# A change to a kernel

A Trainium2 kernel in Tile. Each change is traced through the code before it is run; then its result is given, and at the end why.

## The inputs

From the reference program:

~~~python
D_MODEL = 1024
BATCH = 1
SEQ = 512
DEPTH = 1
PLE_DIM = 256
D_FF = 4 * D_MODEL
EPS = 1e-6
RET_HEADS = 4
RET_DK = 128
RET_DV = 256
RET_CHUNK = 128
RET_QK = RET_HEADS * RET_DK
RET_V = RET_HEADS * RET_DV
ATT_PATTERNS = ((128, 1), (512, 4), (2048, 16))
N_GROUPS = len(ATT_PATTERNS)
ATT_HEADS = 4
ATT_HD = 128
ATT_W = ATT_HEADS * ATT_HD
ROPE_THETA = 10000.0
N_BRANCH = 2
IN_SIZES = (RET_QK, RET_QK, RET_V, RET_V,
            N_GROUPS * ATT_W, N_GROUPS * ATT_W, N_GROUPS * ATT_W,
            N_BRANCH * D_MODEL)
D_IN = int(sum(IN_SIZES))
IN_OFFSETS = tuple(int(o) for o in np.cumsum(IN_SIZES)[:-1])
kernel_name = "hybrid_gated_retention_dilated_attn_block"
_drawn_inputs = setup_inputs
def setup_inputs(seed: int = 0) -> dict:
    key = jax.random.key(seed)
    ks = jax.random.split(key, 20)
    f32 = jnp.float32
    def nrm(k, shape, scale):
        return jax.random.normal(k, shape, f32) * scale
    def gain(k, shape):
        return 1.0 + 0.02 * jax.random.normal(k, shape, f32)
    return {
        "x": nrm(ks[0], (BATCH, SEQ, D_MODEL), 1.0),
        "p": nrm(ks[1], (DEPTH, BATCH, SEQ, PLE_DIM), 1.0),
        "w_in": nrm(ks[2], (DEPTH, D_MODEL, D_IN), D_MODEL ** -0.5),
        "b_gate": nrm(ks[3], (DEPTH, N_BRANCH * D_MODEL), 0.01),
        "g_mix": gain(ks[4], (DEPTH, D_MODEL)),
        "q_gain": gain(ks[5], (DEPTH, N_GROUPS, ATT_HD)),
        "k_gain": gain(ks[6], (DEPTH, N_GROUPS, ATT_HD)),
        "ret_gn": gain(ks[7], (DEPTH, RET_V)),
        "w_ret_out": nrm(ks[8], (DEPTH, RET_V, D_MODEL), RET_V ** -0.5),
        "w_att_out": nrm(ks[9], (DEPTH, ATT_W, D_MODEL), ATT_W ** -0.5),
        "w_o": nrm(ks[10], (DEPTH, D_MODEL, D_MODEL), D_MODEL ** -0.5),
        "g_mlp": gain(ks[11], (DEPTH, D_MODEL)),
        "w_up": nrm(ks[12], (DEPTH, D_MODEL, D_FF), D_MODEL ** -0.5),
        "w_down": nrm(ks[13], (DEPTH, D_FF, D_MODEL), D_FF ** -0.5),
        "g_ple": gain(ks[14], (DEPTH, D_MODEL)),
        "w_ple_proj": nrm(ks[15], (DEPTH, PLE_DIM, D_MODEL), PLE_DIM ** -0.5),
        "w_ple_gate": nrm(ks[16], (DEPTH, D_MODEL, D_MODEL), D_MODEL ** -0.5),
    }
def setup_inputs(seed=0):
    import zlib
    import numpy as np
    out = dict(_drawn_inputs(seed))
    spreads = {}
    factors = {'b_gate': 28.29,
     'g_mix': 4.202,
     'q_gain': 39.781,
     'k_gain': 39.525,
     'ret_gn': 21.755,
     'g_mlp': 12.223,
     'g_ple': 200.0,
     'p': 8.0,
     'w_ple_proj': 8.0,
     'w_ple_gate': 8.0}
    for name, (base, spread) in spreads.items():
        noise = np.random.default_rng([zlib.crc32(name.encode()), seed]).standard_normal(out[name].shape)
        drawn = base * np.exp(spread * noise) if base else spread * noise
        out[name] = __import__('jax').numpy.asarray(drawn.astype(out[name].dtype))
    for name, factor in factors.items():
        out[name] = (out[name] * factor).astype(out[name].dtype)
    return out
~~~

## The kernel

This version passes the check below. Parts that the changes do not touch are left out, as marked.

~~~python
from contextlib import ExitStack
import numpy as np
import concourse.bacc as bacc
import concourse.bass as bass
import concourse.tile as tile
from concourse import mybir
from concourse.bass_utils import run_bass_kernel_spmd
from concourse.masks import make_identity
F32 = mybir.dt.float32
F32R = mybir.dt.float32r
AF = mybir.ActivationFunctionType
ALU = mybir.AluOpType
AX = mybir.AxisListType
P = 128
S = 512
D = 1024
NT = S // P
KD = D // P
DFF = 4 * D
NF = DFF // 512
H = 4
HD = 128
NG = 3
DIL = 4
EPS = 1e-6
SCALE = HD ** -0.5
NEG = -3.0e38
WARM = 10
GG = (2, 4)
RQ, RK, RV, RG = 0, 512, 1024, 2048
AQ, AK, AV = 3072, 4608, 6144
GR, GA = 7680, 8704
def shape_constants():
    f = np.float32
    pos = np.arange(S, dtype=f)
    lin = np.arange(64, dtype=f) * f(1 / 63)
    ret = (1 / (10000.0 ** lin.astype(np.float64)).astype(f)).astype(f)
    rope = np.power(10000.0, (-np.arange(0, HD, 2, dtype=f) / f(HD)).astype(np.float64)).astype(f)
    cst = np.zeros((2, S, 2, HD), f)
    for n, fr in enumerate((rope, ret)):
        ang = (pos[:, None] * fr[None]).astype(np.float64)
        c, s = np.cos(ang).astype(f), np.sin(ang).astype(f)
        cst[n, :, 0] = np.concatenate([c, c], 1)
        cst[n, :, 1] = np.concatenate([-s, s], 1)
    i, j = np.arange(P)[:, None], np.arange(P)[None]
    mask = np.full((P, 4 * P), NEG, f)
    mask[:, 0:P][j >= i] = 0.0
    mask[:, P : 2 * P][j <= i] = 0.0
    mask[:, 2 * P : 3 * P][j <= i] = 0.0
    mask[:, 3 * P :][(j <= i) & ((i - j) % 4 == 0)] = 0.0
    log_g = np.log1p(-np.exp2(-5.0 - np.arange(H, dtype=np.float64)))
    dec = np.zeros((P, 2 * H + 1, P), f)
    for h in range(H):
        dec[:, h] = np.where(i <= j, np.exp(log_g[h] * np.maximum(j - i, 0)) * HD ** -0.5, 0.0)
        dec[:, H + h] = np.exp(log_g[h] * (j + 1))
        dec[:, 2 * H, h] = np.exp(log_g[h] * (P - 1 - i[:, 0])) * HD ** -0.5
    return {"c_rot": cst.reshape(2 * S, 2 * HD), "c_mask": mask, "c_dec": dec.reshape(P, -1)}
CHUNK_DECAY = [float(np.exp(P * np.log1p(-np.exp2(-5.0 - h)))) for h in range(H)]
def R(ap):
    return ap.bitcast(F32R)
class Block:
    def __init__(self, ctx, tc, a):
        self.tc, self.nc, self.a = tc, tc.nc, a
        pool = lambda n, b, **k: ctx.enter_context(tc.tile_pool(name=n, bufs=b, **k))
        self.const = pool("const", 1)
        self.wraw = pool("wraw", 6)
# ... lines 67 to 69 left out
        self.tabp = pool("tabp", 4)
        self.sm = pool("sm", 8)
        self.psg = pool("psg", 4, space=bass.MemoryType.PSUM)
        self.psa = pool("psa", 4, space=bass.MemoryType.PSUM)
        self.dram = pool("dram", 1, space=bass.MemoryType.DRAM)
# ... lines 75 to 78 left out
        self.done = set()
        self.pinned = False
        self.hook = None
        self.plan, self.raws, self.loaded, self.used = [], [], [], 0
    def later(self, lag, fn, key=None):
        self.queue.append((self.clock + lag, fn, key))
    def pop(self, i):
        _, fn, key = self.queue.pop(i)
        fn()
        if key is not None:
            self.done.add(key)
    def tick(self):
        self.clock += 1
        for i, (ready, _, _) in enumerate(self.queue):
            if ready <= self.clock:
                self.pop(i)
                return
    def force(self, key):
        while key not in self.done:
            self.pop(0)
    def nm(self, s):
        self.n += 1
        return f"{s}{self.n}"
    def big(self, s="b"):
        return self.bigp.tile([P, 4, 512], F32, tag="big", name=self.nm(s))
    def tmp(self, s="t"):
        return self.tmpp.tile([P, 512], F32, tag="tmp", name=self.nm(s))
    def small(self, w, s="s"):
        return self.sm.tile([P, w], F32, tag=f"sm{w}", name=self.nm(s))
    def bank(self, s="pa"):
        return self.psa.tile([P, 512], F32, tag="psa", name=self.nm(s))
    def gbank(self, s="pg"):
        return self.psg.tile([P, 512], F32, tag="psg", name=self.nm(s))
    def evac(self, out, in_, scale=None):
# ... lines 113 to 119 left out
    AHEAD = 2
    def plan_rows(self, w, c0, nk, r0=0):
        for u in range(nk // 2):
            self.plan.append((w[r0 + 256 * u : r0 + 256 * (u + 1), c0 : c0 + 512], None))
    def plan_seven(self, w, r0):
# ... lines 125 to 136 left out
        for u in range(2):
            self.plan.append(((q(0, 0, u), q(0, 1, u)), None))
    def plan_cols(self, w, c0, nk):
        for u in range(nk // 4):
            self.plan.append((w[512 * u : 512 * (u + 1), c0 : c0 + 256], None))
    def fetch(self, n):
        while len(self.raws) < min(len(self.plan), n):
            src, g0 = self.plan[len(self.raws)]
            add = None
            if isinstance(src, tuple):
                src, add = src[0], src[1:]
            if src is None:
                self.raws.append((self.raws[add[0]][0], add[1]))
                continue
            raw = self.wraw.tile([P, 1024], F32, tag="raw", name=self.nm("raw"))
            k = src.shape[0] // P
            raw = raw.rearrange("p (k n) -> p k n", k=k)
            rows = lambda v: v.rearrange("(k p) n -> p k n", p=P)
            self.nc.sync.dma_start(raw, rows(src))
            if add is not None:
                g0 = self.wraw.tile([P, 1024], F32, tag="raw", name=self.nm("raw2")).rearrange("p (k n) -> p k n", k=k)
                self.nc.sync.dma_start(g0, rows(add[0]))
            self.raws.append((raw, g0))
    def ahead(self, n):
        while len(self.loaded) < min(len(self.plan), self.used + n):
            i = len(self.loaded)
            self.fetch(i + 1)
            raw, g0 = self.raws[i]
            src = self.plan[i][0]
            if isinstance(src, tuple) and src[0] is None:
                self.nc.vector.tensor_tensor(raw, raw, self.raws[g0][0], op=ALU.subtract)
                g0 = None
            elif isinstance(src, tuple):
                self.nc.vector.tensor_tensor(raw, raw, g0, op=ALU.add)
                g0 = None
            self.loaded.append(self.split_unit(raw, g0))
    def units(self, n):
        self.ahead(n + (0 if self.pinned else self.AHEAD))
        out = self.loaded[self.used : self.used + n]
        self.used += n
        return out
    def split_unit(self, raw, g0):
        nc = self.nc
        k = raw.shape[1]
        hi = self.wsp.tile([P, 1024], F32, tag="whi", name=self.nm("whi")).rearrange("p (k n) -> p k n", k=k)
        lo = self.wsp.tile([P, 1024], F32, tag="wlo", name=self.nm("wlo")).rearrange("p (k n) -> p k n", k=k)
        if g0 is None:
            for i in range(k) if self.pinned else [slice(0, k)]:
                if self.hook is not None:
                    self.hook(i)
                self.pin(nc.scalar.activation(R(hi[:, i]), raw[:, i], AF.Copy))
                nc.vector.tensor_tensor(R(lo[:, i]), raw[:, i], hi[:, i], op=ALU.subtract)
        else:
            for i in range(k):
                g = self.gcol[:, g0 + i : g0 + i + 1]
                self.pin(nc.scalar.activation(R(hi[:, i]), raw[:, i], AF.Copy, scale=g))
                nc.vector.scalar_tensor_tensor(R(lo[:, i]), raw[:, i], g, hi[:, i], op0=ALU.mult, op1=ALU.subtract)
        return R(hi), R(lo)
    def cols_gemm_halves(self, act, nk, consume, need):
        banks = [self.gbank() for _ in range(4)]
        nu = nk // 4
        us = self.units(2 * nu)
        for half in range(2):
# ... lines 200 to 202 left out
            for n in range(4):
# ... lines 204 to 211 left out
                if half == 1:
                    consume(n, banks[n])
    def mm3(self, ps, sh, sl, mh, ml, first, last, more=False):
        t = self.nc.tensor
        t.matmul(ps, sh, mh, start=first, stop=False, skip_group_check=more)
        t.matmul(ps, sh, ml, start=False, stop=False, skip_group_check=more)
        t.matmul(ps, sl, mh, start=False, stop=last, skip_group_check=more)
    def rows_gemm(self, act, nk, consume, perm=False, group=2, need=None, halves=False):
        banks = [None] * NT
        nu = nk // 2
        for u0 in range(0, nu, group):
            us = self.units(min(group, nu - u0))
            for t in range(NT):
                if need is not None:
                    need(t)
                if u0 == 0:
                    banks[t] = self.gbank()
                cols = [slice(0, 512)] if not (halves and t == NT - 1) else [slice(0, 256), slice(256, 512)]
                for c in cols:
                    if c.start:
                        banks[t] = self.gbank()
                    for u, (wh, wl) in enumerate(us):
                        for k in range(2):
                            kk = 2 * (u0 + u) + k
                            sh, sl = self.stat(act, kk, t, perm)
                            self.mm3(banks[t][:, c], sh, sl, wh[:, k, c], wl[:, k, c], kk == 0, kk == nk - 1)
                        if u0 + u < nu - 1:
                            self.tick()
                    if u0 + len(us) == nu:
                        if len(cols) > 1:
                            consume(t, banks[t], c)
                        else:
                            consume(t, banks[t])
                        self.tick()
# ... lines 246 to 251 left out
    def cols_gemm(self, act, nk, consume):
        banks = [self.gbank(), self.gbank()]
        nu = nk // 4
        us = self.units(nu)
        for n in range(2):
            for u, (wh, wl) in enumerate(us):
                for k in range(4):
# ... lines 259 to 265 left out
                    if k % 2:
                        self.tick()
    def pin(self, ins):
        if self.pinned:
            self.tc.keep_in_program_order(ins)
    def rstd(self, ss, w, count):
        v, r = self.small(w, "v"), self.small(w, "r")
        self.nc.vector.tensor_scalar(v, ss, 1.0 / count, EPS, op0=ALU.mult, op1=ALU.add)
        self.nc.gpsimd.tensor_tensor(r, v, self.mhalf[:, :w], op=ALU.pow)
        return r
    def split_T(self, src, t, gcol, c, dst):
        nc = self.nc
        for part in src:
            n = part.shape[1] // P
            ps = self.bank("pt")
            for k in range(n):
                nc.tensor.transpose(ps[:, k * P : (k + 1) * P], part[:, k * P : (k + 1) * P], self.ident)
            for k in range(n):
                if gcol is None:
                    break
                i, o = ps[:, k * P : (k + 1) * P], slice(t * P, (t + 1) * P)
                kk = c + k
                g = gcol(kk)
                hi, lo = dst[0][kk // 4][:, kk % 4, o], dst[1][kk // 4][:, kk % 4, o]
                nc.scalar.activation(R(hi), i, AF.Copy, scale=g)
                nc.vector.scalar_tensor_tensor(R(lo), i, g, hi, op0=ALU.mult, op1=ALU.subtract)
            if gcol is None:
                pv = ps.rearrange("p (k t) -> p k t", k=4)
                hi, lo = (d[c // 4][:, :, t * P : (t + 1) * P] for d in dst)
                self.pin(nc.scalar.activation(R(hi), pv, AF.Copy))
                nc.vector.tensor_tensor(R(lo), pv, hi, op=ALU.subtract)
            c += n
    def norm_T(self, x, t, goff, dst, key, lag):
        nc = self.nc
        ss = self.small(2, "ss")
        for h in range(2):
            j = self.tmp("j")
            self.pin(nc.scalar.activation(j, x[:, h * 512 : (h + 1) * 512], AF.Square, accum_out=ss[:, h : h + 1]))
        s1 = self.small(1, "s1")
        nc.vector.tensor_tensor(s1, ss[:, 0:1], ss[:, 1:2], op=ALU.add)
        r = self.rstd(s1, 1, D)
        for h in range(2):
            y = self.tmp("y")
            nc.vector.tensor_scalar(y, x[:, h * 512 : (h + 1) * 512], r, None, op0=ALU.mult)
            gain = None if goff is None else lambda k: self.gcol[:, goff + k : goff + k + 1]
            self.later(lag, lambda y=y, h=h: self.split_T([y], t, gain, 4 * h, dst), (key, t, h))
    def new_act(self, nbig, s):
        return ([self.big(s + "h") for _ in range(nbig)], [self.big(s + "l") for _ in range(nbig)])
    def setup(self):
        nc, a = self.nc, self.a
        self.gcol = self.const.tile([P, 48], F32, name="gcol")
        nc.sync.dma_start(self.gcol, a["vec_cols"])
        xr = [self.big("xr") for _ in range(2)]
        self.x_cols = [xr[k // 4][:, k % 4] for k in range(KD)]
        for u in range(KD // 2):
            src, _ = self.plan[u]
            raw = self.wraw.tile([P, 1024], F32, tag="raw", name=self.nm("raw")).rearrange("p (k n) -> p k n", k=2)
            for k in range(2):
                c = slice((2 * u + k) * P, (2 * u + k + 1) * P)
                nc.sync.dma_start(self.x_cols[2 * u + k], a["x_cols"][c])
                nc.sync.dma_start(raw[:, k], src[k * P : (k + 1) * P])
            self.raws.append((raw, None))
        self.x_tiles = []
        xb = [self.big("x") for _ in range(2)]
        for t in range(NT):
            v = xb[t // 2].rearrange("p (t c) n -> p t (c n)", t=2)[:, t % 2]
            nc.sync.dma_start(v, a["x"][0, t * P : (t + 1) * P])
            self.x_tiles.append(v)
        self.ident = self.const.tile([P, P], F32, name="ident")
        make_identity(nc, self.ident)
        warm = self.tmp("warm")
        nc.vector.memset(warm, 0.0)
        wb, wps = warm.bitcast(mybir.dt.bfloat16), self.bank("warm")
        for _ in range(WARM):
            nc.tensor.matmul(wps, wb[:, :P], wb[:, :512], start=True, stop=True)
        self.mhalf = self.const.tile([P, H], F32, name="mhalf")
        nc.gpsimd.memset(self.mhalf, -0.5)
    def load_tables(self):
# ... lines 344 to 349 left out
        mg = self.big("mg")
        self.mask = mg[:, 0]
        nc.sync.dma_start(self.mask, a["c_mask"])
        gv = mg.rearrange("p a b -> p (a b)")[:, 512:].rearrange("p (n w) -> p n w", n=4)
        for n, name in enumerate(("q_gain", "k_gain")):
            g = a[name][0]
            nc.sync.dma_start(gv[:, 2 * n], bass.AP(tensor=g.tensor, offset=g.offset, ap=[[0, P], [1, NG * HD]]))
            for half in range(2):
                nc.sync.dma_start(
                    gv[:, 2 * n + 1].rearrange("p (g e) -> p g e", g=NG)[:, :, half * 64 : half * 64 + 64],
                    bass.AP(tensor=g.tensor, offset=g.offset + 64 * (1 - half), ap=[[0, P], [HD, NG], [1, 64]]))
        self.gains = gv
    def first_panel(self, consume):
        nc = self.nc
# ... lines 364 to 370 left out
        self.pinned = True
# ... lines 372 to 375 left out
        self.pinned = False
        banks = [self.gbank() for _ in range(NT)]
        def part(t, k):
            wh, wl = us[k // 2]
            sh, sl = self.stat(self.hT, k, t, False)
            self.mm3(banks[t], sh, sl, wh[:, k % 2], wl[:, k % 2], k == 0, k == KD - 1)
        for k in range(KD // 2):
            for t in range(NT):
                part(t, k)
        self.token_factors()
        for t in range(NT):
            for k in range(KD // 2, KD):
                part(t, k)
            consume(t, banks[t])
            self.ahead(1 + t // 2)
            self.tick()
    def embed(self):
        nc = self.nc
        pT = self.big("pT")
        raw = self.big("praw")[:, 0:2]
        nc.sync.dma_start(raw, self.a["p_cols"].rearrange("(k p) t -> p k t", p=P))
        hi, lo = pT[:, 0:2], pT[:, 2:4]
        nc.scalar.activation(R(hi), raw, AF.Copy)
        nc.vector.tensor_tensor(R(lo), raw, hi, op=ALU.subtract)
        self.pp_dram = self.dram.tile([S, D], F32, name="pp_dram", tag="pp_dram")
        for half in range(2):
            def store(t, ps):
                o = self.tmp("pp")
                self.evac(o, ps)
                nc.sync.dma_start(self.pp_dram[t * P : (t + 1) * P, 512 * half : 512 * (half + 1)], o)
            self.rows_gemm(([hi], [lo]), 2, store)
    def token_factors(self):
        nc = self.nc
        ss = self.small(NT, "ss")
        for t in range(NT):
            j = self.big("j").rearrange("p a b -> p (a b)")[:, :D] if t == 0 else j
            nc.scalar.activation(j, self.x_tiles[t], AF.Square, accum_out=ss[:, t : t + 1])
        v = self.small(NT, "v")
        self.r = self.const.tile([P, NT], F32, name="r")
        nc.vector.tensor_scalar(v, ss, 1.0 / D, EPS, op0=ALU.mult, op1=ALU.add)
        nc.gpsimd.tensor_tensor(self.r, v, self.mhalf[:, :NT], op=ALU.pow)
        d = self.dram.tile([S, 1], F32, name="r_dram", tag="r_dram")
        nc.sync.dma_start(d.rearrange("(t p) c -> p (t c)", p=P), self.r)
        self.r_perm = self.const.tile([P, NT], F32, name="r_perm")
        nc.sync.dma_start(self.r_perm, d.rearrange("(l r) c -> l (r c)", r=DIL))
    def spread_factors(self):
        ps = self.bank("pc")
        for t in range(NT):
            self.nc.tensor.transpose(ps[:, t * P : (t + 1) * P], self.r[:, t : t + 1].to_broadcast([P, P]), self.ident)
        self.r_free = self.tabp.tile([P, S], F32, tag="tab", name="r_free")
        self.nc.scalar.activation(self.r_free, ps, AF.Copy)
    def rotate(self, zn, C, Sn):
        nc = self.nc
        t1, t2, o = self.tmp("ro"), self.tmp("ro"), self.tmp("ro")
        v4 = lambda ap: ap.rearrange("p (h e) -> p h e", h=H)
        bc = lambda ap, w: ap.unsqueeze(1).to_broadcast([P, H, w])
        nc.vector.tensor_tensor(v4(t1), v4(zn), bc(C, HD), op=ALU.mult)
        for half in range(2):
            o0, i0 = half * 64, 64 - half * 64
            nc.vector.tensor_tensor(v4(t2)[:, :, o0 : o0 + 64], v4(zn)[:, :, i0 : i0 + 64],
                                    bc(Sn[:, o0 : o0 + 64], 64), op=ALU.mult)
        nc.vector.tensor_tensor(o, t1, t2, op=ALU.add)
        return o
    def heads_T(self, rots, perm, lag):
        out = self.big("hT")
        def head(h):
# ... lines 442 to 451 left out
    def tables(self, g, n):
        C = self.tabp.tile([P, NT, HD], F32, tag="tab", name=self.nm("C"))
        Sn = self.tabp.tile([P, NT, HD], F32, tag="tab", name=self.nm("S"))
# ... lines 455 to 459 left out
    def att_proj(self, g, n):
        nc = self.nc
        lazy = g == 0 and n == 0
        tabs = [] if lazy else [self.tables(g, n)]
        rots = []
        def consume(t, ps):
            ss = self.small(H, "ss")
            j = self.tmp("j")
            zn = self.tmp("zn")
            nc.scalar.activation(zn, ps, AF.Copy, scale=self.r[:, t : t + 1])
            ps = zn
            for h in range(H):
                c = slice(h * HD, (h + 1) * HD)
                nc.scalar.activation(j[:, c], ps[:, c], AF.Square, accum_out=ss[:, h : h + 1])
            r = self.rstd(ss, H, HD)
            nc.vector.tensor_tensor(zn.rearrange("p (h e) -> p h e", h=H), zn.rearrange("p (h e) -> p h e", h=H),
                                    r.unsqueeze(2).to_broadcast([P, H, HD]), op=ALU.mult)
            if not tabs:
                tabs.append(self.tables(g, n))
            C, Sn = tabs[0]
            rots.append(self.rotate(zn, C[:, t], Sn[:, t]))
        if lazy:
            self.first_panel(consume)
        else:
            self.rows_gemm(self.hT, KD, consume)
        return self.heads_T(rots, g > 0, 12)
    def v_proj(self, perm):
        v = self.big("v")
        r = self.r_perm if perm else self.r
        self.rows_gemm(self.hT, KD, lambda t, ps: self.evac(v[:, t], ps, r[:, t : t + 1]), perm=perm)
        return v
# ... lines 491 to 504 left out
    def transpose4(self, e):
        ps = self.bank("pe")
        for k in range(4):
            self.nc.tensor.transpose(ps[:, k * P : (k + 1) * P], e[:, k * P : (k + 1) * P], self.ident)
        pT = self.tmp("pT")
        self.evac(pT, ps)
        return pT
    def attention(self, g):
        nc = self.nc
        qT = self.att_proj(g, 0)
        kT = self.att_proj(g, 1)
        v = self.v_proj(g > 0)
        oT = self.big("oT")
        st = self.const.tile([P, NT, 2, H], F32, name=f"st{g}")
        def scores(r):
# ... lines 520 to 559 left out
    def to_strided(self, st):
        nc = self.nc
        d = self.dram.tile([S, 2 * H], F32, name="st_dram", tag="st_dram")
        nc.sync.dma_start(d.rearrange("(a u) c -> u a c", u=P), st.rearrange("p a k h -> p a (k h)"))
        out = self.const.tile([P, NT, 2, H], F32, name="st0p")
        nc.sync.dma_start(out.rearrange("p r k h -> p (r k h)"), d.rearrange("(l r) c -> l (r c)", r=DIL))
        return out
    def merge(self, groups, oh, ol):
        nc = self.nc
        groups[0] = (groups[0][0], self.to_strided(groups[0][1]))
        t3 = lambda s: self.sm.tile([P, NT, H], F32, tag="sm16", name=self.nm(s))
# ... lines 571 to 591 left out
        cs = []
        for g in range(NG):
            c = t3("c")
            nc.vector.tensor_tensor(c, es[g], inv, op=ALU.mult)
            cs.append(c)
        accs = [None] * H
        nat = lambda ap: ap.rearrange("p (l r) -> p r l", r=DIL)
        def weigh(h, g):
            self.force(("att", g, NT - 1))
            ps = self.bank("pc")
            for r in range(DIL):
                nc.tensor.transpose(ps[:, r * P : (r + 1) * P],
                                    cs[g][:, r, h : h + 1].to_broadcast([P, P]), self.ident)
            t = self.tmp("mt")
            nc.vector.tensor_tensor(t, groups[g][0][:, h], ps, op=ALU.mult)
            if g == 0:
                accs[h] = t
                return
            n = self.tmp("mt")
            nc.vector.tensor_tensor(n, accs[h], t, op=ALU.add)
            accs[h] = n
            if g == NG - 1:
                av = n.rearrange("p (r l) -> p r l", r=DIL)
                nc.scalar.activation(R(nat(oh[:, h])), av, AF.Copy)
                nc.vector.tensor_tensor(R(nat(ol[:, h])), av, nat(oh[:, h]), op=ALU.subtract)
        for h in range(H):
            for g in range(NG):
                self.later(8, lambda h=h, g=g: weigh(h, g), ("O", h, g))
    def ret_proj(self, extra=None):
        rots = []
        def consume(t, ps):
            z = self.tmp("rz")
            self.nc.scalar.activation(z, ps, AF.Copy, scale=self.r[:, t : t + 1])
            rots.append(self.rotate(z, self.rc[:, 1, t, :HD], self.rc[:, 1, t, HD:]))
            if extra is not None:
                extra(t, rots[t])
        self.rows_gemm(self.hT, KD, consume)
        return self.heads_T(rots, False, 7)
    def retention(self):
        nc = self.nc
        v4 = lambda ap: ap.rearrange("p (h e) -> p h e", h=H)
        inner = self.tabp.tile([P, H, P], F32, tag="tab", name="inner")
        qdec = self.tabp.tile([P, H, P], F32, tag="tab", name="qdec")
        kdec = self.const.tile([P, H], F32, name="kdec")
# ... lines 636 to 639 left out
        def decayed(t, k):
            if t < NT - 1:
                nc.vector.tensor_tensor(v4(kd[:, t]), v4(k), kdec.unsqueeze(2).to_broadcast([P, H, HD]), op=ALU.mult)
# ... lines 643 to 649 left out
        A = ([], [])
        for pr in range(2):
            v = self.v_proj(False)
            G = self.big("G")
            def consume(t, ps):
                s = self.tmp("sg")
                r = self.r[:, t : t + 1]
                nc.scalar.activation(s, ps, AF.Sigmoid, scale=r)
                nc.vector.scalar_tensor_tensor(G[:, t], ps, r, s, op0=ALU.mult, op1=ALU.mult)
# ... lines 659 to 706 left out
    def mix(self, A, O):
        nc = self.nc
        mx = self.new_act(2, "m")
        self.spread_factors()
        for c in range(0, 4, 2):
            parts = {}
            for br, act, nk, bo in (("a", O, H, 40), ("r", A, KD, 32)):
                for cc in (c, c + 1):
                    sg = []
                    def gate(n, ps):
                        s = self.tmp("gs")
                        b = bo + 2 * cc + n
                        nc.vector.tensor_tensor(s, ps, self.r_free, op=ALU.mult)
                        nc.scalar.activation(s, s, AF.Sigmoid, bias=self.gcol[:, b : b + 1])
                        sg.append(s)
# ... lines 722 to 756 left out
        hi, lo, src = w(U[0][j]), w(U[1][j]), z[:, 1:8].rearrange("p a b -> p (a b)")
        nc.scalar.activation(R(hi), src, AF.Copy)
        nc.vector.tensor_tensor(R(lo), src, hi, op=ALU.subtract)
    def seven_gemm(self, U, xs, ready):
        nc = self.nc
        LEFT = {1: 3, 2: 4, 3: 0, 4: 6, 5: 1, 6: 5, 7: 2}
        banks = {}
        def product(m, bank, u, first, last):
            (wh, wl), = self.units(1)
            for p in range(2):
                if first:
                    banks[bank, p] = self.gbank() if m in (3, 4) else self.bank("pb")
                ps = banks[bank, p]
                for k in range(2):
                    kk = 2 * u + k
                    c = slice(LEFT[m] * 256 + p * P, LEFT[m] * 256 + (p + 1) * P)
                    sh, sl = (R(U[i][kk].rearrange("p a b -> p (a b)")[:, c]) for i in range(2))
                    self.mm3(ps, sh, sl, wh[:, k], wl[:, k], first and k == 0, last and k == 1, m != bank)
                self.tick()
        X = lambda i, j, p: xs[2 * i + p][:, 512 * j : 512 * (j + 1)]
        def acc(x, v, op=ALU.add):
            nc.vector.tensor_tensor(x, x, v, op=op)
        for u in range(2):
            for m in (4, 3, 5):
                product(m, m, u, u == 0, u == 1)
        m4 = []
        for p in range(2):
            t = self.tmp("m4")
            nc.scalar.activation(t, banks[4, p], AF.Copy)
            m4.append(t)
            acc(X(0, 1, p), banks[3, p])
            acc(X(0, 1, p), banks[5, p], ALU.subtract)
        for u in range(2):
            product(2, 4, u, False, u == 1)
        for p in range(2):
            acc(X(1, 0, p), banks[4, p])
            acc(X(1, 1, p), banks[4, p], ALU.subtract)
        for u in range(2):
            product(1, 1, u, u == 0, u == 1)
        for p in range(2):
            acc(m4[p], banks[1, p])
            acc(X(0, 0, p), m4[p])
            acc(X(1, 1, p), m4[p])
        for u in range(2):
            product(7, 5, u, False, u == 1)
        for p in range(2):
            acc(X(0, 0, p), banks[5, p])
            if ready is not None:
                ready(p)
        for u in range(2):
            product(6, 3, u, False, u == 1)
        for p in range(2):
            acc(X(1, 1, p), banks[3, p])
            if ready is not None:
                ready(2 + p)
    def tail(self, mx):
        nc, a = self.nc, self.a
        xb = [self.big("x1") for _ in range(2)]
        xs = [xb[t // 2].rearrange("p (t c) n -> p t (c n)", t=2)[:, t % 2] for t in range(NT)]
        for t in range(NT):
            nc.sync.dma_start(xs[t], a["x"][0, t * P : (t + 1) * P])
        def add(half):
            def f(t, ps):
                v = xs[t][:, half * 512 : (half + 1) * 512]
                nc.vector.tensor_tensor(v, v, ps, op=ALU.add)
            return f
        self.rows_gemm(mx, KD, add(0))
        h2 = self.new_act(2, "h2")
        def last(t, ps):
            add(1)(t, ps)
            self.norm_T(xs[t], t, 16, h2, "h2", 5)
        self.rows_gemm(mx, KD, last, group=4)
        h3 = None
        for f in range(NF // 2):
            U = [[self.big("uh") for _ in range(4)], [self.big("ul") for _ in range(4)]]
            Z = {}
            def act(b, j, ps):
                r = self.tmp("ur")
                nc.scalar.activation(r, ps, AF.Relu)
# ... lines 836 to 857 left out
            ready = None
            if f == NF // 2 - 1:
                h3 = self.new_act(2, "h3")
                ready = lambda t: self.norm_T(xs[t], t, 24, h3, "h3", 2 if t < 2 else 0)
            self.seven_gemm(U, xs, ready)
        out = self.a["out"][0]
        for half in range(2):
            def fin(t, ps, i=slice(0, 512)):
                s, o = self.tmp("fs"), self.tmp("fo")
                c = slice(half * 512 + i.start, half * 512 + i.stop)
                nc.scalar.activation(s[:, i], ps[:, i], AF.Sigmoid)
                nc.vector.tensor_tensor(o[:, i], s[:, i], pp[half][:, t, i], op=ALU.mult)
                nc.vector.tensor_tensor(s[:, i], o[:, i], xs[t][:, c], op=ALU.add)
                nc.sync.dma_start(out[t * P : (t + 1) * P, c], s[:, i])
            self.rows_gemm(h3, KD, fin, need=lambda t: self.force(("h3", t, 1)), group=GG[half], halves=half == 1)
    def make_plan(self):
        a, w = self.a, self.w_in
        for g in range(NG):
            for c in (AQ, AK, AV):
                self.plan_rows(w, c + 512 * g, KD)
            if g == 0:
                for half in range(2):
                    self.plan_rows(a["w_ple_proj"][0], 512 * half, 2)
        for c in (RQ, RK, RV, RG, RV + 512, RG + 512):
            self.plan_rows(w, c, KD)
        self.plan_mix()
        for half in range(2):
            self.plan_rows(a["w_o"][0], 512 * half, KD)
        for f in range(NF // 2):
            for jj in range(2):
                for b in range(2):
                    self.plan_cols(a["w_up"][0], 512 * (2 * f + b) + 256 * jj, KD)
            self.plan_seven(a["w_down"][0], 1024 * f)
        for half in range(2):
            self.plan_rows(a["w_ple_gate"][0], 512 * half, KD)
    def run(self):
        self.w_in = self.a["w_in"][0]
# ... lines 895 to 897 left out
        groups = []
# ... lines 899 to 904 left out
        A = self.retention()
        mx = self.mix(A, ([oh], [ol]))
        self.tail(mx)
        assert self.used == len(self.plan) and not self.queue
_INS = ["x", "w_in", "q_gain", "k_gain", "w_ret_out", "w_att_out", "w_o", "w_up", "w_down", "w_ple_proj", "w_ple_gate"]
def kernel(**inputs):
    nc = bacc.Bacc("TRN2", target_bir_lowering=False, num_devices=1, dynamic_dma_scratch_size=4096)
    data = {n: np.ascontiguousarray(inputs[n]) for n in _INS}
    data.update(shape_constants())
    data["x_cols"] = np.ascontiguousarray(inputs["x"][0].T)
    data["p_cols"] = np.ascontiguousarray(inputs["p"][0, 0].T)
    data["vec_cols"] = np.ascontiguousarray(np.concatenate(
        [inputs[n][0] for n in ("g_mix", "ret_gn", "g_mlp", "g_ple", "b_gate")]).reshape(-1, P).T)
    arrays, aps = {}, {}
    for n, v in data.items():
        arrays[f"in_{n}"] = v
        aps[n] = nc.dram_tensor(f"in_{n}", v.shape, mybir.dt.from_np(v.dtype), kind="ExternalInput").ap()
    aps["out"] = nc.dram_tensor("out_0", (1, S, D), F32, kind="ExternalOutput").ap()
    with tile.TileContext(nc) as tc:
        with ExitStack() as ctx:
            Block(ctx, tc, aps).run()
    r = run_bass_kernel_spmd(nc, [arrays], core_ids=[0])
    return r.results[0]["out_0"]
~~~

## The check

Each version is built for the chip and then run in the instruction-level simulator with its race detector on. The run must end, and the outputs must be finite and agree with the reference within bounds. A version can fail by a data race, a semaphore race, a deadlock, NaN or inf, wrong values, a read of memory that it has not written, or a refusal by the build. The simulator fills memory that was never written with NaN and refuses most reads of bytes that still belong to an earlier tile. Tile gives a tile its slot at its first write; tiles of one tag take their slots in the order in which the code first writes them, while other ready work may be reordered; a deadlock over slots is found when the kernel is built.

## Change 1, to the kernel above

~~~diff
--- before.py
+++ after.py
@@ -154,8 +154,7 @@
             rows = lambda v: v.rearrange("(k p) n -> p k n", p=P)
             self.nc.sync.dma_start(raw, rows(src))
             if add is not None:
-                g0 = self.wraw.tile([P, 1024], F32, tag="raw", name=self.nm("raw2")).rearrange("p (k n) -> p k n", k=k)
-                self.nc.sync.dma_start(g0, rows(add[0]))
+                self.nc.gpsimd.dma_start(raw, rows(add[0]), accum_op=ALU.add)
             self.raws.append((raw, g0))
     def ahead(self, n):
         while len(self.loaded) < min(len(self.plan), self.used + n):
@@ -165,9 +164,6 @@
             src = self.plan[i][0]
             if isinstance(src, tuple) and src[0] is None:
                 self.nc.vector.tensor_tensor(raw, raw, self.raws[g0][0], op=ALU.subtract)
-                g0 = None
-            elif isinstance(src, tuple):
-                self.nc.vector.tensor_tensor(raw, raw, g0, op=ALU.add)
                 g0 = None
             self.loaded.append(self.split_unit(raw, g0))
     def units(self, n):
@@ -223,7 +219,7 @@
             us = self.units(min(group, nu - u0))
             for t in range(NT):
                 if need is not None:
-                    need(t)
+                    need(t, u0)
                 if u0 == 0:
                     banks[t] = self.gbank()
                 cols = [slice(0, 512)] if not (halves and t == NT - 1) else [slice(0, 256), slice(256, 512)]
@@ -273,11 +269,11 @@
         self.nc.vector.tensor_scalar(v, ss, 1.0 / count, EPS, op0=ALU.mult, op1=ALU.add)
         self.nc.gpsimd.tensor_tensor(r, v, self.mhalf[:, :w], op=ALU.pow)
         return r
-    def split_T(self, src, t, gcol, c, dst):
+    def split_T(self, src, t, gcol, c, dst, bank=None):
         nc = self.nc
         for part in src:
             n = part.shape[1] // P
-            ps = self.bank("pt")
+            ps = (bank or self.bank)("pt")
             for k in range(n):
                 nc.tensor.transpose(ps[:, k * P : (k + 1) * P], part[:, k * P : (k + 1) * P], self.ident)
             for k in range(n):
@@ -309,12 +305,33 @@
             nc.vector.tensor_scalar(y, x[:, h * 512 : (h + 1) * 512], r, None, op0=ALU.mult)
             gain = None if goff is None else lambda k: self.gcol[:, goff + k : goff + k + 1]
             self.later(lag, lambda y=y, h=h: self.split_T([y], t, gain, 4 * h, dst), (key, t, h))
+    def gain_row(self, name):
+        out = []
+        for h in range(2):
+            g = self.a[name][0]
+            t = self.tabp.tile([P, 512], F32, tag="tab", name=self.nm("gr"))
+            self.nc.sync.dma_start(t, bass.AP(tensor=g.tensor, offset=g.offset + 512 * h, ap=[[0, P], [1, 512]]))
+            out.append(t)
+        return out
+    def gain_T(self, x, t, h, gain, dst, key, lag, bank=None):
+        y = self.tmp("y")
+        self.nc.vector.tensor_tensor(y, x[:, h * 512 : (h + 1) * 512], gain[h], op=ALU.mult)
+        self.later(lag, lambda: self.split_T([y], t, None, 4 * h, dst, bank), (key, t, h))
+    def mean_squares(self, x, v):
+        nc = self.nc
+        ss = self.small(2, "ss")
+        for h in range(2):
+            j = self.tmp("j")
+            nc.scalar.activation(j, x[:, h * 512 : (h + 1) * 512], AF.Square, accum_out=ss[:, h : h + 1])
+        s1 = self.small(1, "s1")
+        nc.vector.tensor_tensor(s1, ss[:, 0:1], ss[:, 1:2], op=ALU.add)
+        nc.vector.tensor_scalar(v, s1, 1.0 / D, EPS, op0=ALU.mult, op1=ALU.add)
     def new_act(self, nbig, s):
         return ([self.big(s + "h") for _ in range(nbig)], [self.big(s + "l") for _ in range(nbig)])
     def setup(self):
         nc, a = self.nc, self.a
-        self.gcol = self.const.tile([P, 48], F32, name="gcol")
-        nc.sync.dma_start(self.gcol, a["vec_cols"])
+        self.gcol = self.const.tile([P, 32], F32, name="gcol")
+        nc.scalar.dma_start(self.gcol, a["vec_cols"])
         xr = [self.big("xr") for _ in range(2)]
         self.x_cols = [xr[k // 4][:, k % 4] for k in range(KD)]
         for u in range(KD // 2):
@@ -331,10 +348,12 @@
             v = xb[t // 2].rearrange("p (t c) n -> p t (c n)", t=2)[:, t % 2]
             nc.sync.dma_start(v, a["x"][0, t * P : (t + 1) * P])
             self.x_tiles.append(v)
+        self.fetch(6)
         self.ident = self.const.tile([P, P], F32, name="ident")
         make_identity(nc, self.ident)
         warm = self.tmp("warm")
         nc.vector.memset(warm, 0.0)
+        nc.scalar.activation(warm[:, 500:501], warm[:, 501:502], AF.Copy)
         wb, wps = warm.bitcast(mybir.dt.bfloat16), self.bank("warm")
         for _ in range(WARM):
             nc.tensor.matmul(wps, wb[:, :P], wb[:, :512], start=True, stop=True)
@@ -351,13 +370,9 @@
         self.mask = mg[:, 0]
         nc.sync.dma_start(self.mask, a["c_mask"])
         gv = mg.rearrange("p a b -> p (a b)")[:, 512:].rearrange("p (n w) -> p n w", n=4)
-        for n, name in enumerate(("q_gain", "k_gain")):
-            g = a[name][0]
-            nc.sync.dma_start(gv[:, 2 * n], bass.AP(tensor=g.tensor, offset=g.offset, ap=[[0, P], [1, NG * HD]]))
-            for half in range(2):
-                nc.sync.dma_start(
-                    gv[:, 2 * n + 1].rearrange("p (g e) -> p g e", g=NG)[:, :, half * 64 : half * 64 + 64],
-                    bass.AP(tensor=g.tensor, offset=g.offset + 64 * (1 - half), ap=[[0, P], [HD, NG], [1, 64]]))
+        g = a["rot_gains"]
+        nc.sync.dma_start(mg.rearrange("p a b -> p (a b)")[:, 512:],
+                          bass.AP(tensor=g.tensor, offset=g.offset, ap=[[0, P], [1, 4 * NG * HD]]))
         self.gains = gv
     def first_panel(self, consume):
         nc = self.nc
@@ -382,21 +397,26 @@
         for k in range(KD // 2):
             for t in range(NT):
                 part(t, k)
+        self.pinned = True
         self.token_factors()
+        self.ahead(2)
+        self.pinned = False
         for t in range(NT):
             for k in range(KD // 2, KD):
                 part(t, k)
             consume(t, banks[t])
-            self.ahead(1 + t // 2)
             self.tick()
-    def embed(self):
-        nc = self.nc
-        pT = self.big("pT")
+    def embed_operands(self):
+        nc = self.nc
+        self.pT = pT = self.big("pT")
         raw = self.big("praw")[:, 0:2]
         nc.sync.dma_start(raw, self.a["p_cols"].rearrange("(k p) t -> p k t", p=P))
         hi, lo = pT[:, 0:2], pT[:, 2:4]
         nc.scalar.activation(R(hi), raw, AF.Copy)
         nc.vector.tensor_tensor(R(lo), raw, hi, op=ALU.subtract)
+    def embed(self):
+        nc = self.nc
+        hi, lo = self.pT[:, 0:2], self.pT[:, 2:4]
         self.pp_dram = self.dram.tile([S, D], F32, name="pp_dram", tag="pp_dram")
         for half in range(2):
             def store(t, ps):
@@ -409,21 +429,18 @@
         ss = self.small(NT, "ss")
         for t in range(NT):
             j = self.big("j").rearrange("p a b -> p (a b)")[:, :D] if t == 0 else j
-            nc.scalar.activation(j, self.x_tiles[t], AF.Square, accum_out=ss[:, t : t + 1])
+            self.pin(nc.scalar.activation(j, self.x_tiles[t], AF.Square, accum_out=ss[:, t : t + 1]))
         v = self.small(NT, "v")
         self.r = self.const.tile([P, NT], F32, name="r")
         nc.vector.tensor_scalar(v, ss, 1.0 / D, EPS, op0=ALU.mult, op1=ALU.add)
         nc.gpsimd.tensor_tensor(self.r, v, self.mhalf[:, :NT], op=ALU.pow)
-        d = self.dram.tile([S, 1], F32, name="r_dram", tag="r_dram")
+        d = self.r_dram = self.dram.tile([S, 1], F32, name="r_dram", tag="r_dram")
         nc.sync.dma_start(d.rearrange("(t p) c -> p (t c)", p=P), self.r)
         self.r_perm = self.const.tile([P, NT], F32, name="r_perm")
         nc.sync.dma_start(self.r_perm, d.rearrange("(l r) c -> l (r c)", r=DIL))
     def spread_factors(self):
-        ps = self.bank("pc")
-        for t in range(NT):
-            self.nc.tensor.transpose(ps[:, t * P : (t + 1) * P], self.r[:, t : t + 1].to_broadcast([P, P]), self.ident)
         self.r_free = self.tabp.tile([P, S], F32, tag="tab", name="r_free")
-        self.nc.scalar.activation(self.r_free, ps, AF.Copy)
+        self.nc.sync.dma_start(self.r_free, self.r_dram.rearrange("t c -> c t").to_broadcast([P, S]))
     def rotate(self, zn, C, Sn):
         nc = self.nc
         t1, t2, o = self.tmp("ro"), self.tmp("ro"), self.tmp("ro")
@@ -513,6 +530,8 @@
         nc = self.nc
         qT = self.att_proj(g, 0)
         kT = self.att_proj(g, 1)
+        if g == 0:
+            self.embed_operands()
         v = self.v_proj(g > 0)
         oT = self.big("oT")
         st = self.const.tile([P, NT, 2, H], F32, name=f"st{g}")
@@ -594,16 +613,24 @@
             c = t3("c")
             nc.vector.tensor_tensor(c, es[g], inv, op=ALU.mult)
             cs.append(c)
-        accs = [None] * H
+        wide = self.tmp("cw")[:, : NG * H * NT]
+        for g in range(NG):
+            nc.vector.tensor_copy(wide[:, g * H * NT : (g + 1) * H * NT].rearrange("p (h r) -> p r h", h=H), cs[g])
+        ps = self.bank("pc")
+        nc.tensor.transpose(ps[: NG * H * NT, :P], wide, self.ident)
+        turned = self.tmp("ct")[: NG * H * NT, :P]
+        nc.scalar.activation(turned, ps[: NG * H * NT, :P], AF.Copy)
+        cd = self.dram.tile([NG * H, S], F32, name="c_dram", tag="c_dram")
+        nc.sync.dma_start(cd.rearrange("a (r l) -> (a r) l", r=DIL), turned)
+        accs, spread = [None] * H, {}
         nat = lambda ap: ap.rearrange("p (l r) -> p r l", r=DIL)
+        def load(h, g):
+            c = spread[h, g] = self.tmp("cb")
+            nc.sync.dma_start(c, cd[g * H + h : g * H + h + 1].to_broadcast([P, S]))
         def weigh(h, g):
             self.force(("att", g, NT - 1))
-            ps = self.bank("pc")
-            for r in range(DIL):
-                nc.tensor.transpose(ps[:, r * P : (r + 1) * P],
-                                    cs[g][:, r, h : h + 1].to_broadcast([P, P]), self.ident)
             t = self.tmp("mt")
-            nc.vector.tensor_tensor(t, groups[g][0][:, h], ps, op=ALU.mult)
+            nc.vector.tensor_tensor(t, groups[g][0][:, h], spread.pop((h, g)), op=ALU.mult)
             if g == 0:
                 accs[h] = t
                 return
@@ -614,9 +641,16 @@
                 av = n.rearrange("p (r l) -> p r l", r=DIL)
                 nc.scalar.activation(R(nat(oh[:, h])), av, AF.Copy)
                 nc.vector.tensor_tensor(R(nat(ol[:, h])), av, nat(oh[:, h]), op=ALU.subtract)
-        for h in range(H):
-            for g in range(NG):
-                self.later(8, lambda h=h, g=g: weigh(h, g), ("O", h, g))
+        items = [(h, g) for h in range(H) for g in range(NG)]
+        for i, (h, g) in enumerate(items):
+            if i == 0:
+                for p in items[:3]:
+                    self.later(4, lambda p=p: load(*p))
+            def step(i=i, h=h, g=g):
+                weigh(h, g)
+                if i + 3 < len(items):
+                    load(*items[i + 3])
+            self.later(8, step, ("O", h, g))
     def ret_proj(self, extra=None):
         rots = []
         def consume(t, ps):
@@ -710,7 +744,7 @@
         self.spread_factors()
         for c in range(0, 4, 2):
             parts = {}
-            for br, act, nk, bo in (("a", O, H, 40), ("r", A, KD, 32)):
+            for br, act, nk, bo in (("a", O, H, 24), ("r", A, KD, 16)):
                 for cc in (c, c + 1):
                     sg = []
                     def gate(n, ps):
@@ -757,7 +791,7 @@
         hi, lo, src = w(U[0][j]), w(U[1][j]), z[:, 1:8].rearrange("p a b -> p (a b)")
         nc.scalar.activation(R(hi), src, AF.Copy)
         nc.vector.tensor_tensor(R(lo), src, hi, op=ALU.subtract)
-    def seven_gemm(self, U, xs, ready):
+    def seven_gemm(self, U, xs, f, ready):
         nc = self.nc
         LEFT = {1: 3, 2: 4, 3: 0, 4: 6, 5: 1, 6: 5, 7: 2}
         banks = {}
@@ -774,8 +808,13 @@
                     self.mm3(ps, sh, sl, wh[:, k], wl[:, k], first and k == 0, last and k == 1, m != bank)
                 self.tick()
         X = lambda i, j, p: xs[2 * i + p][:, 512 * j : 512 * (j + 1)]
-        def acc(x, v, op=ALU.add):
-            nc.vector.tensor_tensor(x, x, v, op=op)
+        def acc(i, j, p, v, sign=0):
+            t, x = 2 * i + p, X(i, j, p)
+            c = sign * NT + t
+            nc.vector.scalar_tensor_tensor(x, v, f[:, c : c + 1], x, op0=ALU.mult, op1=ALU.add)
+        def done(i, j, p):
+            if ready is not None:
+                ready(2 * i + p, j)
         for u in range(2):
             for m in (4, 3, 5):
                 product(m, m, u, u == 0, u == 1)
@@ -784,31 +823,31 @@
             t = self.tmp("m4")
             nc.scalar.activation(t, banks[4, p], AF.Copy)
             m4.append(t)
-            acc(X(0, 1, p), banks[3, p])
-            acc(X(0, 1, p), banks[5, p], ALU.subtract)
+            acc(0, 1, p, banks[3, p])
+            acc(0, 1, p, banks[5, p], 1)
+            done(0, 1, p)
         for u in range(2):
             product(2, 4, u, False, u == 1)
         for p in range(2):
-            acc(X(1, 0, p), banks[4, p])
-            acc(X(1, 1, p), banks[4, p], ALU.subtract)
+            acc(1, 0, p, banks[4, p])
+            done(1, 0, p)
+            acc(1, 1, p, banks[4, p], 1)
         for u in range(2):
             product(1, 1, u, u == 0, u == 1)
         for p in range(2):
-            acc(m4[p], banks[1, p])
-            acc(X(0, 0, p), m4[p])
-            acc(X(1, 1, p), m4[p])
+            nc.vector.tensor_tensor(m4[p], m4[p], banks[1, p], op=ALU.add)
+            acc(0, 0, p, m4[p])
+            acc(1, 1, p, m4[p])
         for u in range(2):
             product(7, 5, u, False, u == 1)
         for p in range(2):
-            acc(X(0, 0, p), banks[5, p])
-            if ready is not None:
-                ready(p)
+            acc(0, 0, p, banks[5, p])
+            done(0, 0, p)
         for u in range(2):
             product(6, 3, u, False, u == 1)
         for p in range(2):
-            acc(X(1, 1, p), banks[3, p])
-            if ready is not None:
-                ready(2 + p)
+            acc(1, 1, p, banks[3, p])
+            done(1, 1, p)
     def tail(self, mx):
         nc, a = self.nc, self.a
         xb = [self.big("x1") for _ in range(2)]
@@ -820,12 +859,22 @@
                 v = xs[t][:, half * 512 : (half + 1) * 512]
                 nc.vector.tensor_tensor(v, v, ps, op=ALU.add)
             return f
-        self.rows_gemm(mx, KD, add(0))
+        g2, g3 = self.gain_row("g_mlp"), self.gain_row("g_ple")
         h2 = self.new_act(2, "h2")
+        v2 = self.const.tile([P, NT], F32, name="v2")
+        f2 = self.const.tile([P, 2 * NT], F32, name="f2")
+        r3 = self.const.tile([P, NT], F32, name="r3")
+        def first(t, ps):
+            add(0)(t, ps)
+            self.gain_T(xs[t], t, 0, g2, h2, "h2", 5)
         def last(t, ps):
             add(1)(t, ps)
-            self.norm_T(xs[t], t, 16, h2, "h2", 5)
+            self.gain_T(xs[t], t, 1, g2, h2, "h2", 3)
+            self.mean_squares(xs[t], v2[:, t : t + 1])
+        self.rows_gemm(mx, KD, first)
         self.rows_gemm(mx, KD, last, group=4)
+        nc.vector.reciprocal(f2[:, :NT], v2)
+        nc.vector.tensor_scalar(f2[:, NT:], f2[:, :NT], -1.0, None, op0=ALU.mult)
         h3 = None
         for f in range(NF // 2):
             U = [[self.big("uh") for _ in range(4)], [self.big("ul") for _ in range(4)]]
@@ -858,18 +907,33 @@
             ready = None
             if f == NF // 2 - 1:
                 h3 = self.new_act(2, "h3")
-                ready = lambda t: self.norm_T(xs[t], t, 24, h3, "h3", 2 if t < 2 else 0)
-            self.seven_gemm(U, xs, ready)
+                halves = [0] * NT
+                def ready(t, j):
+                    late = (t < 2) == (j == 0)
+                    self.gain_T(xs[t], t, j, g3, h3, "h3", 0 if late else 5 - 4 * (t // 2),
+                                None if late else self.gbank)
+                    halves[t] += 1
+                    if halves[t] == 2:
+                        v = self.small(1, "v")
+                        self.mean_squares(xs[t], v)
+                        nc.gpsimd.tensor_tensor(r3[:, t : t + 1], v, self.mhalf[:, :1], op=ALU.pow)
+            if f == NF // 2 - 1:
+                order = self.tc.manual_schedule(engines={nc.scalar.engine, nc.vector.engine})
+                order.__enter__()
+            self.seven_gemm(U, xs, f2, ready)
         out = self.a["out"][0]
         for half in range(2):
+            def need(t, u0):
+                self.force(("h3", t, 0 if u0 < 2 and half == 0 else 1))
             def fin(t, ps, i=slice(0, 512)):
                 s, o = self.tmp("fs"), self.tmp("fo")
                 c = slice(half * 512 + i.start, half * 512 + i.stop)
-                nc.scalar.activation(s[:, i], ps[:, i], AF.Sigmoid)
+                nc.scalar.activation(s[:, i], ps[:, i], AF.Sigmoid, scale=r3[:, t : t + 1])
                 nc.vector.tensor_tensor(o[:, i], s[:, i], pp[half][:, t, i], op=ALU.mult)
                 nc.vector.tensor_tensor(s[:, i], o[:, i], xs[t][:, c], op=ALU.add)
                 nc.sync.dma_start(out[t * P : (t + 1) * P, c], s[:, i])
-            self.rows_gemm(h3, KD, fin, need=lambda t: self.force(("h3", t, 1)), group=GG[half], halves=half == 1)
+            self.rows_gemm(h3, KD, fin, need=need, group=GG[half], halves=half == 1)
+        order.__exit__(None, None, None)
     def make_plan(self):
         a, w = self.a, self.w_in
         for g in range(NG):
@@ -906,15 +970,20 @@
         mx = self.mix(A, ([oh], [ol]))
         self.tail(mx)
         assert self.used == len(self.plan) and not self.queue
-_INS = ["x", "w_in", "q_gain", "k_gain", "w_ret_out", "w_att_out", "w_o", "w_up", "w_down", "w_ple_proj", "w_ple_gate"]
+_INS = ["x", "w_in", "g_mlp", "g_ple", "w_ret_out", "w_att_out", "w_o", "w_up", "w_down", "w_ple_proj", "w_ple_gate"]
 def kernel(**inputs):
     nc = bacc.Bacc("TRN2", target_bir_lowering=False, num_devices=1, dynamic_dma_scratch_size=4096)
     data = {n: np.ascontiguousarray(inputs[n]) for n in _INS}
     data.update(shape_constants())
+    qk = []
+    for n in ("q_gain", "k_gain"):
+        g = inputs[n][0].reshape(NG, 2, HD // 2)
+        qk += [g.reshape(-1), g[:, ::-1].reshape(-1)]
+    data["rot_gains"] = np.ascontiguousarray(np.concatenate(qk)[None])
     data["x_cols"] = np.ascontiguousarray(inputs["x"][0].T)
     data["p_cols"] = np.ascontiguousarray(inputs["p"][0, 0].T)
     data["vec_cols"] = np.ascontiguousarray(np.concatenate(
-        [inputs[n][0] for n in ("g_mix", "ret_gn", "g_mlp", "g_ple", "b_gate")]).reshape(-1, P).T)
+        [inputs[n][0] for n in ("g_mix", "ret_gn", "b_gate")]).reshape(-1, P).T)
     arrays, aps = {}, {}
     for n, v in data.items():
         arrays[f"in_{n}"] = v
~~~

### Trace

1. Hunks in order.
- `fetch`/`ahead`: the second source of a pair is added into `raw` by an accumulating DMA, so the `raw2` tile (tag `raw`, 6 slots) goes.
- `rows_gemm`: `need(t, u0)`. `split_T`: a chosen PSUM allocator.
- New `gain_row` (tag `tab`, 4 slots), `gain_T`, `mean_squares`.
- `setup`: `gcol` 32 wide, `fetch(6)`, one small activation.
- `load_tables`: one broadcast DMA from `rot_gains`.
- `first_panel`/`token_factors`: pinned, `ahead(2)`. `embed_operands` comes earlier.
- `spread_factors`: reads `r_dram`. `merge`: coefficients through DRAM tile `c_dram`, three-deep tmp loads.
- `mix`: gate columns 24/16.
- `seven_gemm`: scaled accumulation and early `done`. `tail`: normalization deferred, manual order on two engines.
- Host arrays.

2. Accumulating DMA. `dma_start(raw, rows(src))` on sync, then `nc.gpsimd.dma_start(raw, rows(add[0]), accum_op=ALU.add)`. Can the add read `raw` before the load lands? Queue order would not protect it, and the Trainium skill warns that an accumulate beside another access of the same bytes needs the earlier completion semaphore. Both calls name the same tile as destination, so Tile records write after write and waits for completion. Accumulate belongs to the gpsimd path, and both sides are fp32. The removed vector add had the same result; `g0` stays None, so `split_unit` takes its first branch. The `src is None` entries reuse `raws[...]`, as before. One slot per pair instead of two lowers pressure on `raw`.

3. Host columns. `g_mix` 8, `ret_gn` 8, `b_gate` 16 make 32. Gate r starts at 16, gate a at 24; the old 32/40 drop by the 16 removed. `rot_gains` is q, q swapped, k, k swapped, each 384: 1536 floats, equal to columns 512..2047 of `mg`. `[:, ::-1]` on (3,2,64) swaps halves as the removed DMAs did. `g_mlp` and `g_ple` are in `_INS`.

4. Setup. `raws` holds 4 entries, so `fetch(6)` writes raw slots 5 and 6 with plan entries 4 and 5, plain rows. The warm activation writes float column 500 with 0; the matmuls read bf16 columns 0..511, floats 0..255. Closed.

5. `first_panel`. Could `ahead(2)` block on weight slots? At that point parts k=0..3 are issued, the last readers of units 0 and 1, so units 4 and 5 can take over two slots even if there were only four. The pinned ACT work waits on x tiles and raw 4, 5, all DMAs issued in `setup`. A stale hook? The old unpinned `ahead` here already passed through `if self.hook is not None` with a slice, but the lines that set it are left out.

6. `embed_operands` allocates `pT` and `praw` before `v` and `oT`. The `big` count and the call of `embed` are left out, so whether this extends a peak cannot be formed. `self.pT` is written in `attention(0)`; `embed` needs it afterwards, and the plan places its weights after that group's AV.

7. `r_free`. `r_dram` row 128t+p holds `r[p,t]`; the broadcast row gives `r_free[:,128t+p]`, the value the transposes gave. The DRAM tile is written in `token_factors`, long before, and Tile tracks it.

8. `merge`. `wide` column 16g+4h+r receives `cs[g][:,r,h]`. The transpose gives [48,128]; `cd.rearrange("a (r l) -> (a r) l")` has row (4g+h)·4+r, the same index. Row 4g+h read back is ordered (r l), as the old `ps` was. All 48 columns and 48 rows are written before being read. Is each load traced before its `spread.pop`? Three loads stand ahead of step 0 in the queue with lag 4 against 8; step i loads item i+3, so step 3 uses step 0's load, and step 11 uses step 8's. `force(("att", ...))` pops from the front, where attention items were queued earlier; their body is partly left out. About four more tmp tiles are live; the tmp count is left out, so a slot deadlock remains possible but unshown.

9. Deferred normalization. `h2` now holds x·g. `act` begins with Relu; the factor `f2 = 1/v2` equals r squared, right if the left-out lines square the Relu result, which they must for the scheme to hold. Do the seven products mix tokens of differing scale? The left operands mix row blocks, but the products recombine into the unscaled result, and the scale is applied per destination: `c = sign * NT + t`, t=2i+p, matching `xs[2*i+p]`. `m4` is kept unscaled by its plain add. Sign 1 uses columns 4..7, which hold the negative. `scalar_tensor_tensor` has one PSUM input at most. `v2` has all four columns before the reciprocal.

10. Half timing. `first` finishes half 0 of `xs[t]`, so `gain_T(...,0)` reads final data; `last` finishes half 1 before `mean_squares`. `split_T` with no gain uses c=4h, so `dst[·][h]`, covering four chunks. Four `tab` tiles are live for `g2` and `g3`; the earlier tab tiles have had their last printed readers.

11. PSUM in the last `seven_gemm`. psg holds banks 4 and 3, two each: full. Tiles (0,1) and (1,1) queue with lag 5; product 2 gives 4 ticks, so they pop no earlier than product 1's first tick, after `acc(1, 1, p, banks[4, p], 1)` ended bank 4. (2,0) and (3,0), lag 1, follow at ticks three and four, reusing psg slots whose evacuation is already issued. psa meanwhile holds banks 5 and 1, full, which explains the gbank argument. The late tiles (0,0),(1,0) pop in product 6, with 1 and 5 read out. No slot waits on a later instruction.

12. Is any block queued early changed afterwards? X01 gets only 3 and 5 before product 6 or 7; X10 only bank 4. X00 completes at bank 5, X11 at bank 3. The accumulation set matches the old one.

13. `h3` readers. Half 0, u0=0 covers kk 0..3, hence `("h3", t, 0)`; u0=2 covers 4..7 and forces 1. Half 1 uses group 4 and forces 1; (t,0) was already forced. For t=2,3 the late half (t,1) is popped by tick or force, so the queue is empty at the assert. `r3[:, t]` is written when both halves are counted, and every t reaches two; `fin` reads it later. Sigmoid's scale accepts a per-partition operand.

14. `manual_schedule` on ACT and DVE. Program order could stall if a weight split needed a slot freed by later matmuls. `units(1)` looks 3 ahead, `units(2)` 4; the last `units(4)` reaches the end of the plan, so 4 live. With four or more weight slots no cycle forms. The fifth gbank of the halved t=3 waits on `fin(0)`, issued earlier.

15. No printed line yields a fault. The riskiest new access is the gbank transposes among live accumulators, closed by lag 5 against four ticks and the `acc` reads of bank 4. Residual doubt lies in tmp and big counts, where a deadlock would show first. The forecast is that the version passes.

Verdict before the run: it passes the check (chance of passing: 77 in 100).

### Result

The version passed the check. It also gave the right result on a Trainium2 chip.

## Why change 1 passed

A near version deadlocked:

~~~text
DeadlockException: Deadlock detected!
Tile pt1516_7638 (needed by I-7639, InstMatmult from kernel.py::278) is waiting for a slot of tag 'psg' of pool 'psg' (bufs=4); all of that tag's slots are held by pg1487_7488, pg1488_7495, pg1492_7509, pg1493_7516.
Tile raw1568_7866 (needed by I-7867, InstDMACopy from kernel.py::155) is waiting for a slot of tag 'raw' of pool 'wraw' (bufs=6); all of that tag's slots are held by raw1520_7666, raw1527_7701, raw1530_7726, raw1533_7745, raw1548_7790, raw1553_7822.
If the tiles on a line above must be live at the same time, raise bufs= for their tag or give some of them another tag.
  line 992, in kernel: with tile.TileContext(nc) as tc:
~~~

From that version to this one:

~~~diff
--- before.py
+++ after.py
@@ -911,5 +911,5 @@
                 def ready(t, j):
                     late = (t < 2) == (j == 0)
-                    self.gain_T(xs[t], t, j, g3, h3, "h3", 0 if late else 3 - 2 * (t // 2),
+                    self.gain_T(xs[t], t, j, g3, h3, "h3", 0 if late else 5 - 4 * (t // 2),
                                 None if late else self.gbank)
                     halves[t] += 1
~~~

The riskiest place is the early `gain_T` with `self.gbank` inside the last `seven_gemm`. Banks 4 and 3 take all four `psg` slots, since `product` uses `self.gbank() if m in (3, 4)`. Bank 4 is last read by `acc(1, 0, p, banks[4, p])` and `acc(1, 1, p, banks[4, p], 1)`, traced after product 2.

`product` ticks once per `p`, so product 2's two calls give four ticks. With `5 - 4 * (t // 2)` the blocks of t=0 and 1 get lag 5 and pop at ticks five and six, inside product 1, after those reads. Blocks t=2 and 3, lag 1, follow at ticks seven and eight.

In the near version lag 3 pops t=0 at tick three, before the bank-4 reads are traced. The message shows the result: a `pt` tile needed by an `InstMatmult` waits for `psg`, held by four `pg` tiles (likely banks 4 and 3). Likely, `manual_schedule` for scalar and vector closes the cycle: the split's copies precede the `acc` reads in program order and wait for the transposes, which wait for the slot those reads free. The `raw` line is likely downstream. That a slot is free only after the last access to its tile is how Tile releases tiles; the message itself names only the waiting tiles and the holders of the slots.

The trace in hindsight. The forecast was right. Step 11 decided it: lag 5 against product 2's four ticks, with bank 4 read out before product 1's first tick; the near version's lag 3 confirms that this margin matters. Step 14 considered the manual order only for weight slots and the halved bank, so the link from that order to the `psg` wait was left unsaid. Steps 6, 8, 9 and 14 leaned on left-out lines: the `big` and `tmp` counts, the squared Relu in `act`, the weight slot count. The pass settles that those do not deadlock or spoil values here; the chip run separately gave the right result.

To carry over. When deferred work takes a slot of a PSUM tag whose slots are all live accumulators, count the ticks between queueing and popping, and check that the pop is traced after the last reads that free a slot, above all when the reading engines are held in program order.
